# A change to a kernel

A Trainium2 kernel in Tile. Each change is traced through the code before it is run; then its result is given, and at the end why.

## The inputs

From the reference program:

~~~python
D_MODEL = 1024
BATCH = 1
SEQ = 256
DEPTH = 1
HEAD_DIM = 128
MOBA_HEADS = 6
MOBA_BLOCK = 256
MOBA_TOPK = 3
MOBA_QCHUNK = 32
GMLP_GROUPS = 6
GMLP_GROUP_DIM = 128
GMLP_CHUNK = 128
XATTN_HEADS = 4
MEM_LEN = 256
ROPE_THETA = 500000.0
ROT_DIM = HEAD_DIM // 4
EPS = 1e-6
A_WIDTH = MOBA_HEADS * HEAD_DIM
B_WIDTH = GMLP_GROUPS * GMLP_GROUP_DIM
C_WIDTH = XATTN_HEADS * HEAD_DIM
IN_SPLITS = (A_WIDTH, A_WIDTH, A_WIDTH, A_WIDTH, B_WIDTH, B_WIDTH, B_WIDTH, C_WIDTH, C_WIDTH, D_MODEL, D_MODEL, D_MODEL)
IN_WIDTH = 4 * A_WIDTH + 3 * B_WIDTH + 2 * C_WIDTH + 3 * D_MODEL
kernel_name = "hybrid_moba_gmlp_xattn_gated_layer"
_drawn_inputs = setup_inputs
def setup_inputs(seed: int = 0) -> dict:
    key = jax.random.key(seed)
    ks = jax.random.split(key, 16)
    f32 = jnp.float32
    def nrm(k, shape, fan_in):
        return jax.random.normal(k, shape, f32) * (fan_in ** -0.5)
    def gain(k, shape):
        return 1.0 + 0.1 * jax.random.normal(k, shape, f32)
    return {
        "x": jax.random.normal(ks[0], (BATCH, SEQ, D_MODEL), f32),
        "mem": jax.random.normal(ks[1], (BATCH, MEM_LEN, D_MODEL), f32),
        "norm_g": gain(ks[2], (DEPTH, D_MODEL)),
        "mem_norm_g": gain(ks[3], (DEPTH, D_MODEL)),
        "final_norm_g": gain(ks[4], (D_MODEL,)),
        "w_in": nrm(ks[5], (DEPTH, D_MODEL, IN_WIDTH), D_MODEL),
        "w_mem_kv": nrm(ks[6], (DEPTH, D_MODEL, 2 * C_WIDTH), D_MODEL),
        "gmlp_ln_g": gain(ks[7], (DEPTH, B_WIDTH)),
        "w_spatial": nrm(ks[8], (DEPTH, GMLP_GROUPS, GMLP_CHUNK, GMLP_CHUNK), GMLP_CHUNK),
        "b_spatial": gain(ks[9], (DEPTH, GMLP_GROUPS, GMLP_CHUNK)),
        "w_branch_a": nrm(ks[10], (DEPTH, A_WIDTH, D_MODEL), A_WIDTH),
        "w_branch_b": nrm(ks[11], (DEPTH, B_WIDTH, D_MODEL), B_WIDTH),
        "w_branch_c": nrm(ks[12], (DEPTH, C_WIDTH, D_MODEL), C_WIDTH),
        "w_out": nrm(ks[13], (DEPTH, D_MODEL, D_MODEL), D_MODEL),
    }
def setup_inputs(seed=0):
    import zlib
    import numpy as np
    out = dict(_drawn_inputs(seed))
    spreads = {}
    factors = {'mem_norm_g': 8.0, 'gmlp_ln_g': 2.676, 'b_spatial': 4.25}
    for name, (base, spread) in spreads.items():
        noise = np.random.default_rng([zlib.crc32(name.encode()), seed]).standard_normal(out[name].shape)
        drawn = base * np.exp(spread * noise) if base else spread * noise
        out[name] = __import__('jax').numpy.asarray(drawn.astype(out[name].dtype))
    for name, factor in factors.items():
        out[name] = (out[name] * factor).astype(out[name].dtype)
    return out
~~~

## The kernel

This version passes the check below. Parts that the changes do not touch are left out, as marked.

~~~python
from contextlib import ExitStack
import numpy as np
import concourse.bass as bass
import concourse.tile as tile
from concourse import mybir
from concourse._compat import with_exitstack
from concourse.masks import make_identity
F32 = mybir.dt.float32
F32R = mybir.dt.float32r
BF16 = mybir.dt.bfloat16
AF = mybir.ActivationFunctionType
OP = mybir.AluOpType
AX = mybir.AxisListType
PSUM = bass.MemoryType.PSUM
D = 1024
S = 256
KD = D // 128
HA, GB, HC = 6, 6, 4
AW, BW, CW = 768, 768, 512
EPS = 1e-6
SCALE = 128 ** -0.5
NEG = -3.0e38
CH = 1024
PIECE = 2 * CH
NG = 2 * KD
# ... lines 26 to 49 stand in the diff
TOK = ("vvb",)
HALVES = [("v", 0), ("k", 0), ("v", 1), ("k", 1), ("v", 2), ("k", 2), ("v", 3), ("k", 3), ("v", 4), ("k", 4), ("v", 5),
          ("k", 5), ("k", 6), ("k", 7), ("v", 6), ("v", 7)]
PLAN = plan()
PE, DVE, ACT, POOL, QUEUE = range(5)
class Units:
    def __init__(self, start, ahead, margin):
        self.t, self.ahead, self.margin = [start] * 5, ahead, margin
        self.todo, self.end, self.room = [], {}, 0.0
    def add(self, name, e, us, fn, after=(), first=False, wait=0.0, due=10 ** 6):
        self.todo.insert(0 if first else len(self.todo), (name, e, us, fn, tuple(after), wait, due))
    def chain(self, name, *parts, after=(), due=10 ** 6, first=False):
        for i, (e, us, fn) in enumerate(parts):
            n = name if i == len(parts) - 1 else f"{name}.{i}"
            self.add(n, e, us, fn, after, due=due[i] if isinstance(due, list) else due, first=first)
            after = [n]
    def run(self, e, us, ready=0.0):
        self.t[e] = max(self.t[e], ready) + us
        if e == POOL:
            self.t[DVE] += 0.4 * us
        return self.t[e]
    def ready(self, after):
        return max([self.end[a] for a in after], default=0.0) + 0.1
    def fits(self, u, i, pe, now):
        name, e, us, fn, after, wait, due = u
        if pe != (e == PE) or any(a not in self.end for a in after):
# ... lines 76 to 84 left out
    def slot(self, i, pe):
        now, u = self.t[PE], True
        while u:
# ... lines 88 to 90 left out
            if u:
                self.todo.remove(u)
                name, e, us, fn, after, wait, due = u
                at = self.ready(after)
                self.end[name] = (at if e is None else self.run(e, us, at)) + wait
                fn()
@with_exitstack
def tile_hybrid_layer(ctx: ExitStack, tc: tile.TileContext, mw, xT, mem, x, fin_g, ln_g, w, ws, w_sp, b_sp, rope, out):
    nc = tc.nc
    ctx.enter_context(tc.manual_schedule())
    const = ctx.enter_context(tc.tile_pool(name="const", bufs=1))
    act = ctx.enter_context(tc.tile_pool(name="act", bufs=1))
    wts = ctx.enter_context(tc.tile_pool(name="wts", bufs=1))
    work = ctx.enter_context(tc.tile_pool(name="work", bufs=2))
    psum = ctx.enter_context(tc.tile_pool(name="psum", bufs=1, space=PSUM))
    V = {}
    def slot_tile(name, shape, tag, dt=F32):
        V[name] = act.tile(shape, dt, name=name, tag=tag)
        return V[name]
# ... lines 110 to 113 left out
    def bank():
        return psum.tile([128, 512], F32, name="aux", tag="aux", bufs=4)
    def acc_bank():
        return psum.tile([128, 512], F32, name="acc", tag="acc", bufs=4)
# ... lines 118 to 122 left out
    raw, hi, lo = {}, {}, {}
    chunks = []
# ... lines 125 to 127 left out
        elif name in TOK:
            chunks += [("tok", name, g * 512, 2 * i) for i in range(4)]
        elif name in ("st", "br"):
# ... lines 131 to 136 left out
    at_br = {k[1:]: i for i, k in enumerate(chunks) if k[0] == "br"}
# ... lines 138 to 143 left out
        raw[j] = wts.tile([128, PIECE], F32, name="raw", tag="raw", bufs=RAW)
# ... lines 145 to 181 left out
    def split2(src, dh, dl):
        nc.scalar.activation(dh, src, AF.Copy)
        nc.vector.tensor_tensor(dl, src, dh.bitcast(F32), OP.subtract)
    XW = S + 512
    st = [act.tile([128, NG + 4 * XW], F32, name="st0", tag="p1"), act.tile([128, 4 * XW], F32, name="st1", tag="p2")]
    gain = st[0][:, 0:NG]
    gains = const.tile([128, NG], F32, name="gains")
    def st_k(k, a, b):
        o = (NG if k < 4 else 0) + (k % 4) * XW
        return st[k // 4][:, o + a:o + b]
    def load_st(queue, k, a, b):
        o = 0 if k < 4 else -NG - 4 * XW
        row, at = (NG + XW, 0) if k == 0 else (XW, 128 * (NG + k * XW))
# ... lines 195 to 197 left out
        queue.dma_start(st[k // 4][:, o + a:o + b], src)
    def mem_k(k):
        return st_k(k, 0, S)
    def load_wk(queue, k):
        src = bass.AP(tensor=w.tensor, offset=w.offset + (2 + k // 4) * 128 * PIECE + (k % 4) * 512,
                      ap=[[PIECE, 128], [1, 512]])
        queue.dma_start(raw[2 + k // 4][:, (k % 4) * 512:(k % 4) * 512 + 512], src)
    def load_x(parts=1):
        slot_tile("xk", [128, 2, D], "xr")
        for i in range(parts):
            rows = slice(2 * i // parts, 2 * (i + 1) // parts)
# ... lines 209 to 219 stand in the diff
    load_st(nc.sync, 0, 0, S + 256)
    load_st(nc.scalar, 0, S + 256, XW)
    for k in range(KD):
        if k:
            load_st(nc.sync, k, 0, XW)
        load_wk(nc.sync, k)
# ... lines 226 to 232 left out
    def load_mem():
        for t, g in enumerate(("och", "ocl")):
            slot_tile(f"mm{t}", [128, D], g)
            nc.sync.dma_start(V[f"mm{t}"], mem[:, t, :])
    ones = const.tile([128, 128], F32R, name="ones")
    eps = const.tile([128, 1], F32, name="eps")
    ident = const.tile([128, 128], F32, name="ident")
    make_identity(nc, ident)
    nc.gpsimd.memset(eps, EPS)
    nc.gpsimd.tensor_copy(ones, nc.const_aps.tensor(1.0, (128, 128), F32))
    nc.scalar.preload_act_table(AF.Sqrt)
    warm = nc.const_aps.tensor(1.0, (128, 512), BF16)
    wp = bank()
    for n in 8 * [512]:
        nc.tensor.matmul(wp[:, 0:n], warm[:, 0:128], warm[:, 0:n], start=True, stop=True)
    mh, ml = pair("m", "x2", KD)
    def join_pair(name, h):
        if h % 2 == 0:
            V["j" + name] = work.tile([128, 2, S], F32, name="jt", tag="jt", bufs=3)
        return V["j" + name]
    rstd = const.tile([128, 2], F32, name="rstd")
    rstm = const.tile([128, 2], F32, name="rstm")
    ssx = const.tile([128, 2], F32, name="ssx")
    ssm = const.tile([128, 2], F32, name="ssm")
    bc = {}
    def row_squares(src, acc):
        nc.scalar.activation(src, src, AF.Square, accum_out=acc)
    rts = const.tile([128, 4], F32, name="rts")
    def rms_rows(acc, dst, rt):
        return (ACT, 0.35, lambda: nc.scalar.activation(rt, acc, AF.Sqrt, bias=eps, scale=1.0 / D)), \
            (DVE, 0.2, lambda: nc.vector.reciprocal(dst, rt))
    def rms_diag(r, name):
        bc["d" + name] = dg = work.tile([128, 2, 2, 128], F32R, name="dg", tag="jt", bufs=3)
        for t in range(2):
            nc.vector.tensor_scalar(dg[:, 0, t, :], ident, r[:, t:t + 1], None, op0=OP.mult)
            nc.vector.scalar_tensor_tensor(dg[:, 1, t, :], ident, r[:, t:t + 1], dg[:, 0, t, :].bitcast(F32),
                                           op0=OP.mult, op1=OP.subtract)
    def rms_bcast(name):
        bc["p" + name] = bank()
        for i in range(2):
            nc.tensor.matmul(bc["p" + name][:, 0:S], ones, bc["d" + name][:, i].rearrange("p t s -> p (t s)"),
                             start=i == 0, stop=i == 1)
    def rms_out(name):
        bc[name] = work.tile([128, S], F32, name="bc", tag="ssq", bufs=1)
        nc.scalar.activation(bc[name], bc["p" + name][:, 0:S], AF.Copy)
    def rms_all(name, r):
        return (DVE, 1.2, lambda: rms_diag(r, name)), (PE, 0.24, lambda: rms_bcast(name)), \
            (ACT, 0.4, lambda: rms_out(name))
    def gain_hi(src, g, dh):
        nc.scalar.activation(dh, src, AF.Copy, scale=g)
    def gain_lo(src, g, dh, dl):
        nc.vector.scalar_tensor_tensor(dl, src, g, dh.bitcast(F32), op0=OP.mult, op1=OP.subtract)
    def split_mem(k, dve=False):
        g = gain[:, KD + k:KD + k + 1]
# ... lines 287 to 291 left out
    def weight_half(c, i):
        what, k = chunks[c][1 + i]
        return st_k(k, S, XW) if what == "v" else raw[2 + k // 4][:, (k % 4) * 512:(k % 4) * 512 + 512]
# ... lines 295 to 310 left out
    acc = {}
    U = Units(4.5, AHEAD, 0.8)
# ... lines 313 to 323 left out
    sig = {}
    def mm_tok(c):
        _, name, o, k0 = chunks[c]
        sh, sl = V["nh"], V["nl"]
# ... lines 328 to 345 left out
    def mm_mvk(c):
# ... lines 347 to 349 left out
        if c == 6:
            rms_bcast("x")
            U.end["xrms.1"] = U.t[PE]
            U.slot(6, False)
        for i, (what, k) in enumerate(chunks[c][1:]):
            wh, wl = (x[c][:, i * 512:(i + 1) * 512] for x in (hi, lo))
            if what == "v":
                parts = (((mh, wh, 0, 256), (mh, wh, 256, 512)) if k == 0 else ((mh, wh, 0, 512),)) \
                    + ((ml, wh, 0, 512), (mh, wl, 0, 512))
                for n, (src, wt, a, b) in enumerate(parts):
                    for t in range(2):
                        nc.tensor.matmul(acc["mv", 0][t][:, a:b], src[:, k, tsl(t)], wt[:, a:b], start=k + n == 0,
                                         stop=k == KD - 1 and n == len(parts) - 1)
            else:
                long = [(p, wh[:, hsl(h)], V["m"][:, k].rearrange("p a s -> p (a s)")) for h, p in enumerate(acc["mk"])]
                short = [(p[:, 0:S], wl[:, hsl(h)], mh[:, k, :]) for h, p in enumerate(acc["mk"])]
                for j, (p, wt, m) in enumerate(short + long if k == KD - 1 else long + short):
                    nc.tensor.matmul(p, wt, m, start=k == 0 and j < HC, stop=k == KD - 1 and j >= HC)
        if chunks[c][2] == ("k", KD - 1):
            for h in range(HC):
                join_half("mk", h, c, acc["mk"][h])
        if c == KD - 1:
            U.add("mve", ACT, 1.25, evict_mv, after=["mrow", f"c{c}"], first=True)
    def sums(i):
        n = V["xt"]
        a11, a12, a21, a22 = (n[:, 4 * k:4 * k + 4, tsl(t)] for t in range(2) for k in range(2))
        o, x, y, op = ((a22, a21, a22, OP.subtract), (a21, a11, a21, OP.subtract), (a11, a22, a11, OP.subtract),
                       (a12, a11, a12, OP.add))[i]
        nc.vector.tensor_tensor(o, x, y, op)
    def sums_hi(i):
        if i == 0:
            pair("s", "x2", KD)
        nc.scalar.activation(V["sh"][:, 4 * i:4 * i + 4, :], V["xt"][:, 4 * i:4 * i + 4, :], AF.Copy)
    def sums_lo(i):
        ks = slice(4 * i, 4 * i + 4)
# ... lines 385 to 390 stand in the diff
        sh, sl = V[src + "h"], V[src + "l"]
# ... lines 392 to 408 stand in the diff
                nc.tensor.matmul(p, x[:, k0 + k, tsl(t)], wt[c][:, a * 512:(a + 1) * 512],
# ... lines 410 to 416 stand in the diff
            U.end[f"p{g}{i}"] = U.run(ACT, 0.62, U.end[f"c{c}"])
            if i == 6:
                b = acc["st", g, "b"]
                later(f"c12{g}", DVE, 0.7, lambda: nc.vector.tensor_tensor(c12, b, c21, OP.subtract),
                      after=[f"p{g}6"], due=c + 2)
        elif i == 2:
            later(f"c11{g}", DVE, 0.7, lambda: nc.vector.tensor_tensor(c11, p, c11, OP.add), due=c + 2)
# ... lines 424 to 439 stand in the diff
    def evict_mv():
        cross_tile()
        slot_tile("mvl", [128, 2, CW], "ga", F32R)
        for t in range(2):
            p, f = acc["mv", 0][t], rstm[:, t:t + 1]
            h, l = V["cx"][:, 2, 2 * t:2 * t + 2, :].rearrange("p a b -> p (a b)"), V["mvl"][:, t, :]
# ... lines 446 to 462 stand in the diff
        p = acc_bank()
        pa, pb = p[:, 0:S], p[:, S:2 * S]
        long = [(p, hi[c][:, hsl(k)], src[:, k].rearrange("p a s -> p (a s)")) for k in range(KD)]
        short = [(pa, lo[c][:, hsl(k)], src[:, k, 0, :]) for k in range(KD)]
        passes = long[:-1] + short + long[-1:]
        for i, (o, wt, m) in enumerate(passes):
            nc.tensor.matmul(o, wt, m, start=i == 0, stop=i == len(passes) - 1)
        join_half(name, h, c, p)
    def join_half(name, h, c, p):
        pa, pb = p[:, 0:S], p[:, S:2 * S]
        def join(dst):
            if name == "mk":
                U.chain(f"mk{h}", (ACT, 0.4, lambda: nc.scalar.activation(dst, pa, AF.Copy)),
                        (DVE, 0.42, lambda: nc.vector.tensor_tensor(dst, dst, pb, OP.add)), after=[f"c{c + (h > 0)}"],
                        due=(7, 9, 9, 10)[h])
                return
            nc.scalar.activation(dst, pa, AF.Copy)
            U.end[f"e{c}{h}"] = U.run(ACT, 0.4, U.end[f"c{c}"])
            later(f"{name}{h}", DVE, 0.42, lambda: nc.vector.tensor_tensor(dst, dst, pb, OP.add), after=[f"e{c}{h}"],
                  due=c + 1)
        if name in ("q", "k"):
            if name == "q" and h == 0:
                slot_tile("qk", [128, HA, 2, S], "p1")
            join(V["qk"][:, h, int(name == "k"), :])
        elif name in ("qc", "mk"):
# ... lines 488 to 491 left out
            if h % 2:
                def high():
                    cross_tile()
                    if lows not in V:
                        slot_tile(lows, [128, HC, S], tag, F32R)
                    nc.scalar.activation(V["cx"][:, i, hs, :], tmp, AF.Copy)
                if i:
                    U.add(f"mkf{h}", DVE, 0.7, lambda: nc.vector.tensor_tensor(
                        tmp, tmp, bc["m"][:, None, :].to_broadcast([128, 2, S]), OP.mult),
                        after=[f"mk{h - 1}", f"mk{h}", "mrms"], first=True)
                U.chain(f"{name}l{h}", (ACT, 0.62, high),
                        (DVE, 0.7, lambda: sub_lo(V[lows][:, hs, :], tmp, V["cx"][:, i, hs, :])),
                        after=[f"mkf{h}"] if i else [f"qc{h - 1}", f"qc{h}"], first=True)
        elif name == "ub":
            if h == 0:
                slot_tile("ub", [128, GB, S], "ub")
            join(V["ub"][:, h, :])
        elif name in ("ga", "gc"):
            if h == 0:
                slot_tile(name, [128, HA if name == "ga" else HC, S], name)
            join(V[name][:, h, :])
        elif name == "gb":
            g = join_pair(name, h)
            join(g[:, h % 2, :])
            if h % 2:
                u = V["ub"][:, h - 1:h + 1, :]
                U.chain(f"gbs{h // 2}", (ACT, 0.62, lambda: nc.scalar.activation(g, g, AF.Silu)),
                        (DVE, 0.69, lambda: nc.vector.tensor_tensor(u, u, g, OP.mult)),
                        after=[f"gb{h - 1}", f"gb{h}", "exps"], due=c + 4)
    mask = const.tile([128, 256], F32, name="mask")
    def setup_consts():
        slot_tile("trig", [128, 2, S], "trig")
# ... lines 524 to 530 left out
    def load_lng():
        slot_tile("lng", [128, BW], "lng")
        nc.sync.dma_start(V["lng"], rows(ln_g, BW))
# ... lines 534 to 541 left out
    def load_bsb():
        slot_tile("bsb", [128, GB, 128], "lng")
        nc.sync.dma_start(V["bsb"].rearrange("p g t -> p (g t)"), rows(b_sp, BW))
    for name, at in (("x0", 14.0), ("x1", 17.0), ("xt0", 21.5), ("xt1", 24.0), ("mem", 33.5)):
        U.end["load_" + name] = at
    for t in range(2):
        U.add(f"xsq{t}", ACT, 1.25, lambda t=t: row_squares(V["xk"][:, t, :], ssx[:, t:t + 1]), after=[f"load_x{t}"],
              due=2 + t)
    U.chain("xrow", *rms_rows(ssx, rstd, rts[:, 0:2]), after=["xsq0", "xsq1"], due=3)
    U.add("xdiag", DVE, 1.2, lambda: rms_diag(rstd, "x"), after=["xrow"], due=3)
    def norm_k(k):
        z = V["xt"][:, k, :]
        nc.vector.scalar_tensor_tensor(z, z, gains[:, k:k + 1], bc["px"][:, 0:S], op0=OP.mult, op1=OP.mult)
    def norm_hi(i):
        if i == 0:
            pair("n", "n2", KD)
        nc.scalar.activation(V["nh"][:, 2 * i:2 * i + 2, :], V["xt"][:, 2 * i:2 * i + 2, :], AF.Copy)
    def norm_lo(i):
        ks = slice(2 * i, 2 * i + 2)
        sub_lo(V["nl"][:, ks, :], V["xt"][:, ks, :], V["nh"][:, ks, :])
    for k in range(KD):
        U.add(f"nm{k}", DVE, 0.42, lambda k=k: norm_k(k), after=["xrms.1", f"load_xt{k // 4}"] + ["s9"] * (k > 3), due=6 if k < 4 else 7)
# ... lines 564 to 573 stand in the diff
    U.chain("mrow", *rms_rows(ssm, rstm, rts[:, 2:4]), after=["msq0", "msq1"])
    U.add("consts", POOL, 1.3, setup_consts, after=["nx3"], wait=4.0)
    U.add("gmlp", None, 0, load_lng, after=["vvb.0"], wait=8.0)
    U.add("wsp", None, 0, load_wsp, after=["rout2"], wait=8.0)
    U.add("cut", POOL, 1.6, cut_wsp, after=["wsp"])
    U.add("bsb", None, 0, load_bsb, after=["lna0", "lna1"], wait=8.0)
    def load_fin():
        slot_tile("fing", [128, D], "ga")
        nc.sync.dma_start(V["fing"], rows(fin_g, D))
    def mid_tile():
        if "mid" not in V:
            slot_tile("mid", [128, HC, 512], "xr")
    def rope_move(r, back):
        mid_tile()
        rows = V["mid"][:, HC - 1, 0:S]
# ... lines 589 to 591 left out
    def rope_pair(r):
        x, sh = (V["mid"][:, HC - 1, i * S:i * S + S] for i in range(2))
        nc.vector.stream_shuffle(sh, x, [(i + 16) % 32 for i in range(32)])
        nc.vector.tensor_tensor(sh, sh, V["trig"][:, 1, :], OP.mult)
        nc.vector.tensor_tensor(x, x, V["trig"][:, 0, :], OP.mult)
        nc.vector.tensor_tensor(x, x, sh, OP.add)
# ... lines 598 to 645 left out
    def a_pT(h):
        p = ST["a", h][0]
        ST["ap", h] = bank()
        transpose4(ST["ap", h], [p[:, hsl(j)] for j in range(3)])
    def a_pT_out(h):
        ST["aT", h] = work.tile([128, 384], F32, name="pt", tag="pt1", bufs=2)
        nc.scalar.activation(ST["aT", h], ST["ap", h][:, 0:384], AF.Copy)
    def a_pv(h):
        p = ST["aT", h]
        ST["ao", h] = ps = bank()
        nc.tensor.matmul(ps[:, 0:S], V["va"][:, 0, hsl(h)], p[:, 0:S], start=True, stop=False)
        nc.tensor.matmul(ps[:, 128:256], V["va"][:, 1, hsl(h)], p[:, S:384], start=False, stop=True)
    def a_out(h):
        nc.scalar.activation(V["qk"][:, h, 0, :], ST["ao", h][:, 0:S], AF.Copy)
    def back(stage, n):
        n -= 3 if stage == "p" else 2
        return [] if n < 0 else [f"c{stage}{n}" if n < HC else f"a{stage}{n - HC}"]
    lst = const.tile([128, 2, 2], F32, name="lst")
    lrs = const.tile([128, 2], F32, name="lrs")
    lrt = const.tile([128, 2], F32, name="lrt")
    def ln_stats():
        for t in range(2):
            st = work.tile([128, 2, 6], F32, name="bst", tag="bst")
# ... lines 669 to 678 stand in the diff
        nc.vector.scalar_tensor_tensor(vb, vb, lst[:, t, 0:1], V["lng"], op0=OP.subtract, op1=OP.mult)
    def ln_scale(t):
        nc.scalar.activation(V["vb"][:, t, :], V["vb"][:, t, :], AF.Copy, scale=lrs[:, t:t + 1])
    def c_scores(h):
        cx = V["cx"]
        ST["cs", h] = ps = bank()
        for t in range(2):
            mm3(ps[:, t * S:(t + 1) * S], cx[:, 0, h, tsl(t)], V["qcl"][:, h, tsl(t)], cx[:, 1, h, :],
                V["mkl"][:, h, :], True, True)
    def c_max(h):
        ps = ST["cs", h]
        mx = work.tile([128, 2], F32, name="mx", tag="mx", bufs=3)
        nc.vector.tensor_reduce(mx, ps.rearrange("p (t k) -> p t k", t=2), axis=AX.X, op=OP.max)
        ST["cm", h] = (softmax_max(mx), (ps[:, 0:256], ps[:, 256:512]))
    def c_pT(h):
        p = ST["c", h][0]
        ST["cp", h] = bank()
        transpose4(ST["cp", h], [p[:, hsl(j)] for j in (0, 2, 1, 3)])
    def c_pT_out(h):
        ps = ST["cp", h]
        nc.scalar.activation(p_tiles("c", h, ps), ps, AF.Copy)
    def c_pv(h):
        _, pth, ptl = ST["cT", h]
        mv = V["cx"][:, 2].rearrange("p (t a) b -> p t (a b)", t=2)
        ST["co", h] = ps = bank()
        for m in range(2):
            ms = slice(m * S, (m + 1) * S)
            mm3(ps[:, 0:S], mv[:, m, hsl(h)], V["mvl"][:, m, hsl(h)], pth[:, ms], ptl[:, ms], m == 0, m == 1)
    def c_out(h):
# ... lines 708 to 710 left out
        nc.scalar.activation(V["oc"][:, h, :], ST["co", h][:, 0:S], AF.Copy)
    for h in range(HC):
        U.chain(f"cs{h}", (PE, 0.72, lambda h=h: c_scores(h)), (DVE, 0.9, lambda h=h: c_max(h)),
                (ACT, 1.15, lambda h=h: softmax_exp("c", h)),
                after=[f"qcl{h | 1}", f"mkl{h | 1}", "sqrts"] + back("p", h))
        U.chain(f"cn{h}", (DVE, 0.2, lambda h=h: softmax_sum("c", h)), (ACT, 0.85, lambda h=h: softmax_norm("c", h)),
                after=[f"cs{h}"])
        U.chain(f"cp{h}", (PE, 0.44, lambda h=h: c_pT(h)), (ACT, 0.62, lambda h=h: c_pT_out(h)), after=[f"cn{h}"] + back("v", h))
        U.chain(f"cv{h}", (DVE, 0.68, lambda h=h: p_lo("c", h, 512)), (PE, 0.72, lambda h=h: c_pv(h)),
                (ACT, 0.4, lambda h=h: c_out(h)), after=[f"cp{h}", "mvl0", "mvl1"])
    for h in range(HA):
        if h % 2 == 0:
            r = h // 2
            U.add(f"rin{r}", QUEUE, 1.6, lambda r=r: rope_move(r, False), wait=8.5,
                  after=[f"{n}{i}" for i in (h, h + 1) for n in "qk"] + ["consts"] + ([f"rout{r - 1}"] if r else []))
            U.add(f"rp{r}", DVE, 1.65, lambda r=r: rope_pair(r), after=[f"rin{r}"])
            U.add(f"rout{r}", QUEUE, 1.6, lambda r=r: rope_move(r, True), after=[f"rp{r}"], wait=6.5)
        U.chain(f"as{h}", (PE, 0.66, lambda h=h: a_scores(h)), (DVE, 0.9, lambda h=h: a_max(h)),
                (ACT, 1.0, lambda h=h: softmax_exp("a", h)), after=[f"rout{h // 2}", "sqrts"] + back("p", HC + h))
        U.chain(f"an{h}", (DVE, 0.2, lambda h=h: softmax_sum("a", h)), (ACT, 0.75, lambda h=h: softmax_norm("a", h)),
# ... lines 731 to 744 stand in the diff
        for a in range(2):
            g = 2 * i + a
            for t in range(2):
                nc.tensor.matmul(pv[:, a, t, :], V["vb"][:, t, hsl(g)], V["wsp"][:, g, :],
                                 start=True, stop=True)
    def mix_bias(i):
        pv = ST["mp", i].rearrange("p (g t s) -> p g t s", g=2, t=2)
        ST["mix", i] = tmp = work.tile([128, 2, 2, 128], F32, name="mt2", tag="p", bufs=3)
# ... lines 753 to 757 left out
    def two_split(name, views, after, due=10 ** 6):
        def hi_part():
            src, dh, _ = views()
            nc.scalar.activation(dh, src, AF.Copy)
# ... lines 762 to 764 left out
        U.chain(name, (ACT, 0.6, hi_part), (DVE, 0.68, lo_part), after=after, due=due)
    def alloc(*specs):
        def fn():
            for s in specs:
                slot_tile(*s)
        return fn
    def alloc_a():
        slot_tile("ah", [128, HA, S], "ga", F32R)
        low = slot_tile("al0", [128, 4, S], "gc", F32R), slot_tile("al1", [128, 2, S], "v1", F32R)
        V["al"] = [low[0][:, 0:2, :], low[0][:, 2:4, :], low[1]]
    U.add("oaTa", None, 0, alloc_a, after=["ga_0", "ga_1", "ga_2", "gc_0", "gc_1", f"av{HA - 1}"])
    last_st = max(c for c in range(n_br) if chunks[c][0] == "st")
# ... lines 777 to 785 stand in the diff
        U.chain(f"mix{i}", (PE, 0.82, lambda i=i: mix_unit(i)), (DVE, 0.85, lambda i=i: mix_bias(i)),
                after=["lna0", "lna1", "cut", "bsb"])
    for i in range(3):
        U.add(f"mg{i}", DVE, 0.69, lambda i=i: nc.vector.tensor_tensor(
            V["ub"][:, 2 * i:2 * i + 2, :].rearrange("p g s -> p (g s)"),
            V["ub"][:, 2 * i:2 * i + 2, :].rearrange("p g s -> p (g s)"),
            ST["mix", i].rearrange("p g t s -> p (g t s)"), OP.mult),
            after=[f"mix{i}", f"gbs{i}"], due=chunks.index(("fea", "gb", 2 * i + 1)) + 5)
    U.add("obTa", None, 0, alloc(("obh", [128, GB, S], "vb", F32R), ("obl", [128, GB, S], "v0", F32R)),
          after=["mix0", "mix1", "mix2"])
    for i in range(3):
        hs = slice(2 * i, 2 * i + 2)
        two_split(f"obT{i}", lambda hs=hs: (V["ub"][:, hs, :], V["obh"][:, hs, :], V["obl"][:, hs, :]),
                  [f"mg{i}", "obTa"], due=at_br[0, 3 + i] - 2)
# ... lines 800 to 806 stand in the diff
    BR = [("a", k) for k in range(HA)] + [("b", k) for k in range(GB)] + [("c", k) for k in range(HC)]
    def y_units(half, i, after):
        k = slice(4 * half + 2 * i, 4 * half + 2 * i + 2)
        def turn():
            ST["y", half, i] = bank()
            transpose4(ST["y", half, i], [sig[half][:, t, hsl(2 * i + a)] for a in range(2) for t in range(2)])
            split2(ST["y", half, i].rearrange("p (k s) -> p k s", k=2), V["yh"][:, k, :], V["yl"][:, k, :])
            U.run(DVE, 0.7, U.run(ACT, 0.62, U.t[PE]))
        U.add(f"yt{half}{i}", PE, 0.44, turn, after=after, due=10 ** 6 if half else at_br[1, 6])
    def mm_br(c):
        _, half, part = chunks[c]
        src = {"a": (V["ah"], None, HA, 0), "b": (V["obh"], V["obl"], GB, 2),
               "c": (V["och"], V["ocl"], HC, 4)}
        for i in range(2):
            br, k = BR[2 * part + i]
            sh, sl, n, gi = src[br]
            if k == 0:
                acc[br] = [acc_bank(), acc_bank()]
            for t in range(2):
                low = sl[:, k, tsl(t)] if sl is not None else V["al"][k // 2][:, k % 2, tsl(t)]
                mm3(acc[br][t], sh[:, k, tsl(t)], low, hi[c][:, i * 512:(i + 1) * 512],
                    lo[c][:, i * 512:(i + 1) * 512], k == 0, k == n - 1)
        if k == n - 1:
            for t in range(2):
                y, sg = (sig[g + half][:, t, :] for g in (0, gi))
                nc.vector.tensor_tensor(sg, acc[br][t], sg, OP.mult)
                if br != "a":
                    nc.vector.tensor_tensor(y, y, sg, OP.add)
                U.end[f"y{c}"] = U.run(DVE, 0.7 if br == "a" else 1.4, U.end[f"c{c}"])
            if br == "c":
                for i in range(2):
                    y_units(half, i, [f"y{c}", f"c{last_st}"])
    ss = const.tile([128, 2, 4], F32, name="ss")
    fb = const.tile([128, 4], F32, name="fb")
    def residual_parts():
        V["identr"] = work.tile([128, 128], F32R, name="identr", tag="ssq", bufs=1)
        nc.scalar.activation(V["identr"], ident, AF.Copy)
        V["xks"] = [work.tile([128, 256], F32R, name="xks", tag=g, bufs=2) for g in ("qh", "ql")]
        split2(V["xk"][:, 1, 768:D], *V["xks"])
    def mm_out(c, t, a=0, b=512):
        _, col, k0 = chunks[c]
        n = (col, t, a if (col, t) == (1, 1) else 0)
        last = n == (1, 1, 256)
        if n not in acc:
            acc[n] = bank() if last or not col else acc_bank()
            if last:
                for i, part in enumerate(V["xks"]):
                    nc.tensor.matmul(acc[n][:, a:b], V["identr"], part, start=i == 0, stop=False)
        for i in range(2):
            k = k0 + i
            mm3(acc[n][:, a:b], V["yh"][:, k, tsl(t)], V["yl"][:, k, tsl(t)],
                hi[c][:, i * 512 + a:i * 512 + b], lo[c][:, i * 512 + a:i * 512 + b], k == 0 and not last, k == KD - 1)
    def out_part(col, t, a, b, i):
        z = V["xk"][:, t, col * 512 + a:col * 512 + b]
        if (col, t, a) == (1, 1, 256):
            z = acc[col, t, a][:, a:b]
        else:
            nc.vector.tensor_tensor(z, acc[col, t, a][:, a:b], z, OP.add)
        jk = work.tile([128, 512], F32, name="jk", tag="p", bufs=3)
        nc.scalar.activation(jk[:, 0:b - a], z, AF.Square, accum_out=ss[:, t, i:i + 1])
    def out_gain(t, a, b):
        z = V["xk"][:, t, a:b]
        nc.gpsimd.tensor_tensor(z, z, V["fing"][:, a:b], OP.mult)
    def out_bias(t, n):
# ... lines 871 to 874 left out
        nc.vector.tensor_scalar(fb[:, t:t + 1], s, 1.0 / D, EPS, op0=OP.mult, op1=OP.add)
    def out_store(t, n):
        rt = work.tile([128, 1], F32, name="rt1", tag="rt1")
        nc.scalar.activation(rt, ss[:, t, n - 1:n], AF.Sqrt, bias=fb[:, t:t + 1], scale=1.0 / D)
        rf = work.tile([128, 1], F32, name="rf", tag="rf")
        nc.vector.reciprocal(rf, rt)
        z = V["xk"][:, t, :]
        last = acc[1, 1, 256][:, 256:512] if t else z[:, 768:D]
        nc.scalar.activation(z[:, 0:208], z[:, 0:208], AF.Copy, scale=rf)
        nc.vector.tensor_scalar(z[:, 208:512], z[:, 208:512], rf, None, op0=OP.mult)
        nc.sync.dma_start(out[:, t, 0:512], z[:, 0:512])
# ... lines 886 to 892 stand in the diff
            at = free[b] + 1
            dma.setdefault(at, []).append(form_step(*chunks[c][1:3]))
            ready[c // 2] = at
            free[b] = c + 2 - LEAD
    pace = lambda c: 5.0 + sum(SPAN.get(k[0], 2.73) for k in chunks[:c])
    for c, at in ready.items():
        ready[c] = pace(at) + (10.0 if chunks[2 * c][2] in (4, 5, 6, 7) else 6.0)
    for c in range(n_br + 4):
        now[0] = c
        if c == n_br:
            nc.scalar.preload_act_table(AF.Sqrt)
# ... lines 904 to 907 left out
        for fn, *args in dma.pop(c, []):
            fn(*args)
        U.room = sum(SPAN.get(k[0], 2.73) for k in chunks[c:c + LEAD])
        U.slot(c, False)
        if c in (7, 8):
            split_lo(2 * c - 6)
            U.end[f"s{2 * c - 6}"] = U.run(DVE, 1.23, U.t[ACT])
        for e in {5: (), 6: (), 7: (9,), 8: (11,)}.get(c, (s,) if s > 3 else ()):
            if chunks[e][0] == "st":
                raw[e // 2] = form_tile(buf(*chunks[e][1:3]))
                came = ready[e // 2]
# ... lines 919 to 949 left out
    assert not U.todo, [u[0] for u in U.todo]
# ... lines 951 to 953 left out
    for col in range(2):
# ... lines 955 to 974 left out
def kernel(x, mem, norm_g, mem_norm_g, final_norm_g, w_in, w_mem_kv, gmlp_ln_g, w_spatial, b_spatial,
# ... lines 976 to 978 left out
    def tr(a):
        return a[0].T.reshape(KD, 128, S).transpose(1, 0, 2)
    x, mem = np.asarray(x), np.asarray(mem)
    wi = np.asarray(w_in)[0]
    col = {}
    o = 0
    for nm, n in (("qa", AW), ("ka", AW), ("va", AW), ("ga", AW), ("ub", BW), ("vb", BW), ("gb", BW),
                  ("qc", CW), ("gc", CW), ("ma", D), ("mb", D), ("mc", D)):
        col[nm] = wi[:, o:o + n]
        o += n
    def tok(m):
        return m.reshape(2, 4, 128, 512).transpose(0, 2, 1, 3).reshape(-1)
    def fea(ms):
        r = np.stack([m.reshape(KD, 128, 128) for m in ms]).transpose(2, 0, 1, 3)
        return r.reshape(-1)
    wkv = np.asarray(w_mem_kv)[0]
# ... lines 995 to 1006 stand in the diff
        if name == "br":
            parts.append(br[g].reshape(-1))
        elif name == "mvk":
            parts += [tok(cols["mv"]), tok(cols["mk"])]
        elif name in TOK:
            parts.append(tok(cols[name][:, g * 512:(g + 1) * 512]))
        else:
            two.append(cols[name][:, g * 128:(g + 1) * 128])
# ... lines 1015 to 1017 left out
    w = np.concatenate(parts + [wo.reshape(-1)])
    gains = np.concatenate([np.asarray(norm_g)[0].reshape(KD, 128).T, np.asarray(mem_norm_g)[0].reshape(KD, 128).T],
                           axis=1)
    first = w[:2 * 128 * PIECE].reshape(2, 128, 4, 512).transpose(1, 0, 2, 3).reshape(128, KD, 512)
    mw = np.concatenate([tr(mem), first], axis=2)
    mw = [np.concatenate([gains, mw[:, 0]], axis=1)] + [mw[:, k] for k in range(1, KD)]
    pos = np.arange(S, dtype=np.float32)
    inv = (np.float32(500000.0) ** (-np.arange(0, 32, 2, dtype=np.float32) / np.float32(32))).astype(np.float32)
    ang = inv[:, None] * pos[None, :]
    cs, sn = np.cos(ang).astype(np.float32), np.sin(ang).astype(np.float32)
    rope = np.tile(np.stack([np.concatenate([cs, cs]), np.concatenate([-sn, sn])], axis=1), (4, 1, 1))
    arrays = {
        "mw": np.concatenate([a.reshape(-1) for a in mw]),
        "xT": np.ascontiguousarray(tr(x)),
        "mem": np.ascontiguousarray(mem[0].reshape(2, 128, D).transpose(1, 0, 2)),
# ... lines 1033 to 1051 left out
~~~

## The check

Each version is built for the chip and then run in the instruction-level simulator with its race detector on. The run must end, and the outputs must be finite and agree with the reference within bounds. A version can fail by a data race, a semaphore race, a deadlock, NaN or inf, wrong values, a read of memory that it has not written, or a refusal by the build. The simulator fills memory that was never written with NaN and refuses most reads of bytes that still belong to an earlier tile. Tile gives a tile its slot at its first write; tiles of one tag take their slots in the order in which the code first writes them, while other ready work may be reordered; a deadlock over slots is found when the kernel is built. The race detector takes semaphore waits and drains, with what follows from them, as order. Queue order serves between TensorE's matmuls and transposes, except in the row-tile case below; on another engine it does not order a compute instruction's write after an earlier compute instruction's read, whatever the distance. It also counts as data races, when nothing orders them, two engines on one PSUM bank and 32-partition quadrant, reads included; two matmuls from different row tiles of one tiling mode into one bank and quadrant; and two Pool instructions in which different Q7 cores both read or both write the same 16 partitions, the cores being counted from each operand's start partition. A wait on an engine's compute instruction covers its earlier compute instructions. Most reads of SBUF or PSUM bytes last written under another tensor's name are refused, padding included.

## Change 1, to the kernel above

~~~diff
--- before.py
+++ after.py
@@ -26,24 +26,23 @@
 SPAN = {"fea": 2.78, "st": 1.365}
 AHEAD = 1.2
 ORDER = (1, 2, 5, 3, 6, 7, 4)
-FAST = 3
+FAST = 4
 def plan():
-    p = [("mvk", 0)] + [("vvb", g) for g in range(3)]
-    p += [("qc", h) for h in range(HC)]
+    p = [("mvk", 0), ("vvb", 0)]
     st = [("st", (g, i)) for g in range(FAST) for i in ORDER]
-    late = st[15:]
-    del st[15:]
-    for what in ("q0", "", "q1", "", "q2", "", "q3", "", "q4", "ub0", "", "q5", "", "gc0", "", "gc2", "ub2", "",
-                 "ub4", "", "ga0", "", "ga2", "", "ga4", "", "gb0", "", "gb2", "", "gb4", ""):
+    late = st[21:]
+    del st[21:]
+    for what in ("qc0", "", "qc2", "", "q0", "q1", "", "q2", "", "q3", "", "q4", "", "q5", "", "", "ub0", "",
+                 "gc0", "", "gc2", "", "ub2", "", "ub4", "", "ga0", "", "", "ga2", "", "ga4", "", "gb0", "", "gb2", "", "gb4", "", ""):
         if not what:
             p.append(st.pop(0))
-        elif what[0] == "q":
+        elif what[0] == "q" and what[1] != "c":
             p += [("q", int(what[1])), ("k", int(what[1]))]
         else:
             p += [(what[:2], int(what[2]) + i) for i in range(2)]
     assert not st, len(st)
     br = [("br", (h, i)) for h, i in ((0, 0), (0, 1), (0, 2), (1, 0), (1, 1), (1, 2), (0, 3), (1, 3))]
-    for piece, n in zip(br, (1, 1, 1, 1, 1, 1, 0, 0)):
+    for piece, n in zip(br, (1, 1, 1, 1, 1, 1, 1, 0)):
         p += [piece] + late[:n]
         del late[:n]
     return p
@@ -209,11 +208,11 @@
             nc.sync.dma_start(V["xk"][:, rows, :], x[:, rows, :])
     def load_x_row(t):
         if t == 0:
-            slot_tile("xk", [128, 2, D], "xr")
+            slot_tile("xk", [128, 2, D], "mr")
         nc.sync.dma_start(V["xk"][:, t, :], x[:, t, :])
     def load_xt(i):
         if i == 0:
-            slot_tile("xt", [128, KD, S], "mr")
+            slot_tile("xt", [128, KD, S], "xr")
         nc.sync.dma_start(V["xt"][:, 4 * i:4 * i + 4, :], xT[:, 4 * i:4 * i + 4, :])
     raw_alloc(2)
     raw_alloc(3)
@@ -385,6 +384,8 @@
         sub_lo(V["sl"][:, ks, :], V["xt"][:, ks, :], V["sh"][:, ks, :])
     TOKENS = {1: ("n", 0, 0), 2: ("n", 4, 0), 3: ("s", 4, 0), 4: ("n", 4, 1), 5: ("s", 4, 1), 6: ("s", 0, 0),
               7: ("s", 0, 1)}
+    def v_block(o, t):
+        return V["vb"][:, t, 0:512] if o else V["va"][:, t, 256:768]
     def mm_st(c):
         _, g, i, half = chunks[c]
         src, k0, t = TOKENS[i]
@@ -392,17 +393,17 @@
         key = ("st", g, "a" if i in (1, 6, 7, 4) else "b")
         first = half == 0 and i in (1, 2, 5)
         if first:
-            acc[key] = acc_bank() if g < 2 else bank()
+            acc[key] = acc_bank() if g < 3 else bank()
         p = acc[key]
         if i == 1 and half == 0:
-            if g == 0:
+            if g == 1:
                 for o in range(2):
                     slot_tile(f"sig{o}", [128, 2, 512], f"sg{o}")
                     sig[o] = V[f"sig{o}"]
-            else:
-                t2 = slot_tile(f"sigs{g}", [128, 2, 2, 512], ("p2", "p1")[g - 1])
+            elif g:
+                t2 = slot_tile(f"sigs{g}", [128, 2, 2, 512], ("p2", "p1")[g - 2])
                 for o in range(2):
-                    sig[2 * g + o] = t2[:, o]
+                    sig[2 * g - 2 + o] = t2[:, o]
         for a in range(2):
             k = 2 * half + a
             for j, (x, wt) in enumerate(((sh, hi), (sh, lo), (sl, hi))):
@@ -410,7 +411,8 @@
                                  start=first and a + j == 0, stop=half == 1 and a + j == 3, skip_group_check=True)
         if half == 0:
             return
-        c11, c21, c12, c22 = (sig[2 * g + o][:, t, :] for o in ((0, 1) if g < 2 else (1, 0)) for t in range(2))
+        c11, c21, c12, c22 = ((sig[2 * g - 2 + o][:, t, :] if g else v_block(o, t))
+                              for o in ((0, 1) if g < 3 else (1, 0)) for t in range(2))
         if i in (1, 5, 6, 4):
             dst = {1: c11, 5: c22, 6: c21, 4: c21}[i]
             nc.scalar.activation(dst, p, AF.Copy)
@@ -424,16 +426,16 @@
         elif i == 7:
             later(f"c22{g}", DVE, 0.7, lambda: nc.vector.tensor_tensor(c22, c22, p, OP.subtract), due=c + 1)
         def gate(o, after, due):
-            y = sig[2 * g + o]
+            y = sig[2 * g - 2 + o]
             U.add(f"sgm{g}{o}", ACT, 1.1, lambda: nc.scalar.activation(y, y, AF.Sigmoid), after=["silu"] + after, due=due)
-        if g == 2 and i == 7:
-            gate(0, ["c122", "c222"], at_br[0, 7])
-        elif g == 2 and i == 4:
-            gate(1, ["c112", "p24"], at_br[1, 7])
+        if g == 3 and i == 7:
+            gate(0, ["c123", "c223"], at_br[0, 7])
+        elif g == 3 and i == 4:
+            gate(1, ["c113", "p34"], at_br[1, 7])
             pair("y", "n2", KD)
-        elif i == 4:
+        elif g and i == 4:
             for o in range(2):
-                gate(o, [f"c11{g}", f"c12{g}", f"c22{g}", f"p{g}4"], at_br[o, 2 + 3 * g] - o)
+                gate(o, [f"c11{g}", f"c12{g}", f"c22{g}", f"p{g}4"], at_br[o, 3 * g - 1] - o)
     def cross_tile():
         if "cx" not in V:
             slot_tile("cx", [128, 3, HC, S], "p2", F32R)
@@ -446,17 +448,13 @@
             nc.scalar.activation(h, p, AF.Copy, scale=f)
             later(f"mvl{t}", DVE, 0.7, scaled_lo, l, p, f, h, due=now[0] + 2)
     def evict_v(c, o):
-        if o == 0:
-            slot_tile("va", [128, 2, AW], "v0")
-            slot_tile("vb", [128, 2, BW], "vb")
+        slot_tile("va", [128, 2, AW], "v0")
+        slot_tile("vb", [128, 2, BW], "vb")
         for t in range(2):
             p = acc["vvb", o][t]
-            n = max(0, min(512, AW - o))
-            if n:
-                nc.scalar.activation(V["va"][:, t, o:o + n], p[:, 0:n], AF.Copy)
-            if n < 512:
-                nc.scalar.activation(V["vb"][:, t, o + n - AW:o + 512 - AW], p[:, n:512], AF.Copy)
-            U.end[f"vvb.{o}"] = U.run(ACT, 0.75, U.end[f"c{c}"])
+            nc.scalar.activation(V["va"][:, t, 0:256], p[:, 0:256], AF.Copy)
+            nc.scalar.activation(V["vb"][:, t, 512:768], p[:, 256:512], AF.Copy)
+            U.end[f"vvb.{o}"] = U.run(ACT, 0.8, U.end[f"c{c}"])
     def mm_fea(c):
         _, name, h = chunks[c]
         src = V["n"]
@@ -564,10 +562,10 @@
     for i in range(KD // 2):
         U.chain(f"nx{i}", (ACT, 0.62, lambda i=i: norm_hi(i)), (DVE, 0.7, lambda i=i: norm_lo(i)),
                 after=[f"nm{2 * i}", f"nm{2 * i + 1}"] + ["s11"] * (i == 3), due=(6, 6, 8, 9)[i])
-    U.chain("sum", *[(DVE, 0.69, lambda i=i: sums(i)) for i in range(4)], after=["nx3", "c13"], due=24)
+    U.chain("sum", *[(DVE, 0.69, lambda i=i: sums(i)) for i in range(4)], after=["nx3", "c13"], due=17)
     for i in range(2):
         U.chain(f"sx{i}", (ACT, 1.05, lambda i=i: sums_hi(i)), (DVE, 1.28, lambda i=i: sums_lo(i)), after=["sum"],
-                due=26 + i)
+                due=20 - i)
     for t in range(2):
         U.add(f"msq{t}", ACT, 1.25, lambda t=t: row_squares(V[f"mm{t}"], ssm[:, t:t + 1]),
               after=["load_mem"])
@@ -669,10 +667,11 @@
             for i in range(2):
                 nc.vector.bn_stats(st[:, i, :], V["vb"][:, t, 384 * i:384 * (i + 1)])
             nc.vector.bn_aggr(lst[:, t, :], st)
-    U.chain("lnr", (DVE, 2.4, ln_stats),
-            (ACT, 0.3, lambda: nc.scalar.activation(lrt, lst[:, :, 1], AF.Sqrt, bias=eps, scale=1.0)),
-            (DVE, 0.2, lambda: nc.vector.reciprocal(lrs, lrt)), after=["vvb.1024"])
-    U.add("sqrts", None, 0, lambda: None, after=["lnr", "mrow"])
+    U.add("lns", DVE, 2.4, ln_stats, after=["vvb.0", "c120", "c220"])
+    HEADS = [f"as{h}" for h in range(HA)] + [f"cs{h}" for h in range(HC)]
+    U.chain("lnr", (ACT, 1.6, lambda: nc.scalar.activation(lrt, lst[:, :, 1], AF.Sqrt, bias=eps, scale=1.0)),
+            (DVE, 0.2, lambda: nc.vector.reciprocal(lrs, lrt)), after=["lns"] + HEADS)
+    U.add("sqrts", None, 0, lambda: None, after=["mrow"])
     U.chain("mrms", *rms_all("m", rstm), after=["mrow"])
     def ln_centre(t):
         vb = V["vb"][:, t, :]
@@ -731,14 +730,14 @@
                 after=[f"as{h}"])
         U.chain(f"ap{h}", (PE, 0.33, lambda h=h: a_pT(h)), (ACT, 0.52, lambda h=h: a_pT_out(h)),
                 after=[f"an{h}"] + back("v", HC + h))
-        U.chain(f"av{h}", (PE, 0.66, lambda h=h: a_pv(h)), (ACT, 0.4, lambda h=h: a_out(h)), after=[f"ap{h}"])
-    U.add("exps", ACT, 1.4, lambda: nc.scalar.preload_act_table(AF.Silu), after=[f"as{h}" for h in range(HA)] + [f"cs{h}" for h in range(HC)])
+        U.chain(f"av{h}", (PE, 0.66, lambda h=h: a_pv(h)), (ACT, 0.4, lambda h=h: a_out(h)), after=[f"ap{h}", "c110", "p04"])
+    U.add("exps", ACT, 1.4, lambda: nc.scalar.preload_act_table(AF.Silu), after=["lnr"])
     for name, n in (("gc", HC), ("ga", HA)):
         U.add(name + "s", ACT, n * 0.25, lambda name=name: nc.scalar.activation(V[name], V[name], AF.Silu),
               after=["exps"] + [f"{name}{i}" for i in range(n)])
     U.add("silu", ACT, 1.4, lambda: nc.scalar.preload_act_table(AF.Sigmoid), after=["gcs", "gas"] + [f"gbs{i}" for i in range(GB // 2)])
     for t in range(2):
-        U.chain(f"lna{t}", (DVE, 1.0, lambda t=t: ln_centre(t)), (ACT, 0.9, lambda t=t: ln_scale(t)), after=["lnr", "gmlp", f"as{HA - 1}.0"])
+        U.chain(f"lna{t}", (DVE, 1.0, lambda t=t: ln_centre(t)), (ACT, 0.9, lambda t=t: ln_scale(t)), after=["lnr", "gmlp"])
     def mix_unit(i):
         ST["mp", i] = p = bank()
         pv = p.rearrange("p (g t s) -> p g t s", g=2, t=2)
@@ -777,9 +776,9 @@
     for i in range(3):
         hs = slice(2 * i, 2 * i + 2)
         U.add(f"ga_{i}", DVE, 0.69, lambda hs=hs: gate_unit(V["qk"][:, hs, 0, :], V["ga"][:, hs, :]),
-              after=[f"av{2 * i}", f"av{2 * i + 1}", "gas"], due=chunks.index(("st", 2, 1, 0)) - 8)
+              after=[f"av{2 * i}", f"av{2 * i + 1}", "gas"], due=chunks.index(("st", 3, 1, 0)) - 8)
         two_split(f"oaT{i}", lambda i=i, hs=hs: (V["qk"][:, hs, 0, :], V["ah"][:, hs, :], V["al"][i]),
-                  [f"ga_{i}", "oaTa"], due=chunks.index(("st", 2, 1, 0)) - 6 + i)
+                  [f"ga_{i}", "oaTa"], due=chunks.index(("st", 3, 1, 0)) - 6 + i)
     U.add("ocTa", None, 0, alloc(("och", [128, HC, S], "och", F32R), ("ocl", [128, HC, S], "ocl", F32R)),
           after=[f"cs{h}" for h in range(HC)])
     for i in range(3):
@@ -800,7 +799,7 @@
     for i in range(2):
         hs = slice(2 * i, 2 * i + 2)
         U.add(f"gc_{i}", DVE, 0.69, lambda hs=hs: gate_unit(V["oc"][:, hs, :], V["gc"][:, hs, :]),
-              after=[f"cv{2 * i}", f"cv{2 * i + 1}", "gcs"], due=chunks.index(("st", 2, 1, 0)) - 8)
+              after=[f"cv{2 * i}", f"cv{2 * i + 1}", "gcs"], due=chunks.index(("st", 3, 1, 0)) - 8)
         two_split(f"ocT{i}", lambda hs=hs: (V["oc"][:, hs, :], V["och"][:, hs, :], V["ocl"][:, hs, :]),
                   [f"gc_{i}", "ocTa"], due=at_br[0, 6] - 2)
     U.add("fin", None, 0, load_fin, after=[f"c{at_br[1, 2]}"], wait=8.0)
@@ -886,7 +885,7 @@
         nc.scalar.activation(z[:, 512:768], z[:, 512:768], AF.Copy, scale=rf)
         nc.vector.scalar_tensor_tensor(z[:, 768:D], last, rf, V["fing"][:, 768:D], op0=OP.mult, op1=OP.mult)
         nc.sync.dma_start(out[:, t, 512:D], z[:, 512:D])
-    dma, ready, free = {}, {}, [13, 19]
+    dma, ready, free = {}, {}, [6, 9]
     for c in range(n_br):
         if chunks[c][0] == "st" and chunks[c][3] == 0:
             b = buf(*chunks[c][1:3])
@@ -995,12 +994,12 @@
     br = np.concatenate([np.asarray(w_branch_a)[0], np.asarray(w_branch_b)[0], np.asarray(w_branch_c)[0]], axis=0)
     br = br.reshape(4, 4, 128, 2, 512).transpose(3, 0, 2, 1, 4)
     wo = np.asarray(w_out)[0].reshape(2, 4, 128, 2, 512).transpose(0, 3, 2, 1, 4)
-    cols = {"vvb": np.concatenate([col["va"], col["vb"]], axis=1), "q": col["qa"], "k": col["ka"], "ub": col["ub"],
+    cols = {"vvb": np.concatenate([col["va"][:, :256], col["vb"][:, 512:]], axis=1), "q": col["qa"], "k": col["ka"], "ub": col["ub"],
             "ga": col["ga"], "gb": col["gb"], "qc": col["qc"], "gc": col["gc"], "mk": wkv[:, :CW], "mv": wkv[:, CW:],
-            "st": np.concatenate([col["ma"], col["mb"], col["mc"]], axis=1)}
+            "st": np.concatenate([col["va"][:, 256:], col["vb"][:, :512], col["ma"], col["mb"], col["mc"]], axis=1)}
     parts, two = [], []
     ws = np.stack([tok(cols["st"][:, (2 * g + n) * 512:(2 * g + n + 1) * 512]).reshape(2, -1)[k]
-                   for g in range(FAST) for k in range(2) for n in ((0, 1) if g < 2 else (1, 0))])
+                   for g in range(FAST) for k in range(2) for n in ((0, 1) if g < 3 else (1, 0))])
     for name, g in PLAN:
         if name == "st":
             continue
~~~

### Trace

1. The hunks in order:
   - Plan: `FAST = 4`, one `vvb` piece, 21 early `st` pieces and 7 late ones.
   - `load_x_row` and `load_xt`: `xk` goes to tag `mr`, `xt` to `xr`.
   - `mm_st`: new `v_block`; `acc_bank()` for `g < 3`; `sig` indices become `2 * g - 2 + o`; gates are renumbered.
   - `evict_v`: copies 256 columns to `va` and 256 to `vb`.
   - `sum`, `sx`: new due values.
   - Layer norm: `lns` separate, `lnr` after all heads, `sqrts` after `mrow` only.
   - `av` gains `c110`, `p04`; `exps` follows `lnr`; `lna` loses one name.
   - Dues: `("st", 3, 1, 0)`; `free` becomes `[6, 9]`.
   - Host: `cols["vvb"]`, `cols["st"]` and the `ws` order.

2. Plan count. Four groups of seven make 28; `del st[21:]` leaves 21. The blanks are one each after qc0, qc2, q1, q2, q3, q4 (6), two after q5 (8), one each after ub0, gc0, gc2, ub2, ub4 (13), two after ga0 (15), one each after ga2, ga4, gb0, gb2 (19), two after gb4 (21). `assert not st` holds. The late seven meet `(1, 1, 1, 1, 1, 1, 1, 0)`, sum 7. `"qc0"` takes the else branch and gives `("qc", 0)`, `("qc", 1)`; all four qc heads appear once.

3. Chunk numbers, two per `st` piece: mvk 0–7, vvb 8–11, qc0/qc1 12–13, st(0,1) 14–15, qc2/qc3 16–17, st(0,2) 18–19, q0 k0 q1 k1 20–23, st(0,5) 24–25, q2 k2 26–27, st(0,3) 28–29, then st(0,6) 32–33, st(0,7) 36–37, st(0,4) 40–41, st(1,1) 42–43. st(2,1) is 68–69, st(2,4) is 90–91, br(0,0) is 92–93, st(3,1) 94–95, st(3,4) 118–119, and `n_br` is 122. Pieces start on even chunks, so `e // 2` stays valid.

4. Do the columns agree between host and chip? `cols["st"]` is 512 of va from 256, 512 of vb from 0, then 3072 gate columns: 4096, eight blocks of 512. Group 0 takes blocks 0 and 1; `v_block(0)` is `va[:, t, 256:768]`, `v_block(1)` is `vb[:, t, 0:512]`. The `vvb` piece holds `va[:, :256]` and `vb[:, 512:]`, and the two copies put `p[:, 0:256]` and `p[:, 256:512]` there. All 768 columns of both tiles are written.

5. Gate numbering: g=1 gives sig 0, 1; g=2 gives 2, 3; g=3 gives 4, 5, with the o order reversed for g=3 in both host and `mm_st`. `mm_br` reads `sig[g + half]` with offsets 0, 2, 4, that is ma, mb, mc. `("p2", "p1")[g - 2]` keeps the earlier tags. `at_br[o, 3 * g - 1]` gives parts 2 and 5, the former ones. This agrees.

6. Are `va`, `vb` allocated before group 0 writes? `evict_v` belongs to the vvb accumulation ending at chunk 11; the first product is evicted in chunk 15. The lines of `mm_tok` that call it are left out, so the call's exact place is unseen.

7. Does a reader get columns too early? `c11, c21, c12, c22` iterate o, then t: c11 and c21 are va rows 0 and 1, c12 and c22 vb rows. `ln_stats` reads all of vb; `lns` waits on `"vvb.0", "c120", "c220"`. `a_pv` reads all of va; `av` waits on `"c110", "p04"`, and c21's last write is the ACT copy at i=4, whose name is `p04`. Both sets are complete. Tile also tracks the same bytes, since these are views of one tile.

8. Name collision: chunk names are `c{n}`, and Strassen names such as `c110` look the same. Chunk 110 is reached long after av. `c113` comes from st(3,2) at chunk 99 with due 101, before chunk 113; its gate is added at 119. `c123` comes from chunk 111 with due 113, and chunk 123 is later. No early release follows from an overwritten name.

9. PSUM. A group holds its "a" bank from i=1 to i=4 and a "b" bank from i=5 to i=6; i=2's bank is free once c11 is added. Two of four `acc` banks remain for fea heads, as one group follows another. Group 2 is finished at chunk 91; br begins at 92 with two `acc` banks per branch, while group 3 uses `aux`. The Trainium skill's page on PSUM says a first matmul clears the written-bits of its whole bank; each accumulation in `mm_st` has its own bank, and `start=first and a + j == 0` starts each once.

10. Swapped tags. `xk` is 2·1024 and `xt` 8·256 fp32 words: 8 KiB each, no growth. `xr` now carries xt, then `mid`, then the later `xk` of `load_x`, still tagged `xr`. Could `mid` be written while xt is still to be read? xt's last reader is `sums_lo`, with dues 20 and 19. `rin0` needs q0, k0, q1, k1; k1 is chunk 23 and its join has due 24. The sums are therefore emitted first by their dues. `mr` is freed by `row_squares` at dues 2 and 3, earlier than xt freed it; its later users are not printed.

11. `due=20 - i`: sx1 (k 4–7) is due at 19, sx0 at 20, while `pair("s", "x2", KD)` runs only in `sums_hi(0)`. Would sx1 run first and miss `V["sh"]`? Both wait on the same `sum`, and sx0 is first in `todo`. The selection (lines 76–84, 88–90) is left out; `sum`, due at 17, leaves two chunks before any forced choice, so list order would ordinarily take sx0. This remains a risk, not a finding. The first use of s is st(0,5), chunk 24, with `("s", 4, 1)`; both halves are due by then. Product i=6 uses s 0–3 at chunk 32.

12. `x2`: mh and ml are last read in chunk 7; `sum` also waits on `c13`, so `s` follows. sums write xt in place only after nx3, the last reader of the unsummed values.

13. Scheduling cycle? `lnr` waits on `lns` and all `as`, `cs`; these wait on `sqrts` (now `mrow`), rout and the chunks, not on lnr. `exps` follows `lnr`; `gcs`, `gas`, `gbs` follow `exps`; `silu` follows them; lna, mix and obT follow lnr. The graph has no loop. `HEADS` is only a list of names, resolved at run time. The square root is now placed between the exp and silu phases, with 1.6 µs for the table load; ScalarE function sets need loads before use, which the build places.

14. Shared slots later: sigs2 in `p2` begins at chunk 69, against 59 before, so cx has more room. sigs3 in `p1` begins at 95, with qk's last units due by 86 to 90. `obl` in `v0` follows mix; av precedes `ga_` with due 86, obT0 is due at 95.

15. `free = [6, 9]` starts the formed-weight buffers earlier. Their tags and `form_step` are among the lines left out, so no conflict can be shown or excluded.

16. Weighing: columns, names, products, banks and dependencies agree. The riskiest new access is `ln_stats` and `a_pv` reading Strassen-written columns, closed by `after=["vvb.0", "c120", "c220"]` and `"c110", "p04"`. The residual risks are the reversed `sx` due and the earlier formed buffers, which would most likely show as a build failure or a slot deadlock. The forecast is a pass.

Verdict before the run: it passes the check (chance of passing: 66 in 100).

### Result

The version deadlocked.

~~~text
DeadlockException: Deadlock detected!
Tile jt_569 (needed by I-570, InstActivation from kernel.py::477) is waiting for a slot of tag 'jt' (without tag= or offset=, a tile's tag is its name) of pool 'work' (bufs=3); all of that tag's slots are held by jt_340, jt_341, jt_491.
Tile raw_637 (needed by I-638, InstDMACopy from kernel.py::146) is waiting for a slot of tag 'raw' (without tag= or offset=, a tile's tag is its name) of pool 'wts' (bufs=3); all of that tag's slots are held by raw_424, raw_522, raw_606.
If the tiles on a line above must be live at the same time, raise bufs= for their tag or give some of them another tag.
  line 1046, in kernel: with tile.TileContext(nc) as tc:
~~~

## Trying a fix

`jt` has three slots. `jt_340` and `jt_341`, numbered consecutively, are the two `mk` pairs of chunk 7; `jt_491` and `jt_569` are then the `qc0` and `qc2` pairs. I-570 is line 477's ACT copy of `qc2`. `qcl1` frees a `qc` pair; `mkl1` or `mkl3`, behind `mrms`, an `mk` pair. None was issued first, having no due. The new plan moves `qc` from chunks 20-23 to 12, 13, 16, 17. The `raw` line likely follows. A repair must issue `qcl1` before chunk 17 and keep `dg`, also `jt`, from joining three live pairs. `qcl` likely shares a tag with `mm0` or `mm1`, so `mrow` goes first. By `due=20 - i`, `sx1` can precede `sx0`, which alone allocates `sh`: step 11's risk, mended too.

~~~diff
--- before.py
+++ after.py
@@ -377,5 +377,5 @@
         nc.vector.tensor_tensor(o, x, y, op)
     def sums_hi(i):
-        if i == 0:
+        if "sh" not in V:
             pair("s", "x2", KD)
         nc.scalar.activation(V["sh"][:, 4 * i:4 * i + 4, :], V["xt"][:, 4 * i:4 * i + 4, :], AF.Copy)
@@ -500,5 +500,6 @@
                 U.chain(f"{name}l{h}", (ACT, 0.62, high),
                         (DVE, 0.7, lambda: sub_lo(V[lows][:, hs, :], tmp, V["cx"][:, i, hs, :])),
-                        after=[f"mkf{h}"] if i else [f"qc{h - 1}", f"qc{h}"], first=True)
+                        after=[f"mkf{h}"] if i else [f"qc{h - 1}", f"qc{h}", "mrow"], first=True,
+                        due=10 ** 6 if i else c + 2)
         elif name == "ub":
             if h == 0:
@@ -569,6 +570,6 @@
     for t in range(2):
         U.add(f"msq{t}", ACT, 1.25, lambda t=t: row_squares(V[f"mm{t}"], ssm[:, t:t + 1]),
-              after=["load_mem"])
-    U.chain("mrow", *rms_rows(ssm, rstm, rts[:, 2:4]), after=["msq0", "msq1"])
+              after=["load_mem"], due=12 + t)
+    U.chain("mrow", *rms_rows(ssm, rstm, rts[:, 2:4]), after=["msq0", "msq1"], due=14)
     U.add("consts", POOL, 1.3, setup_consts, after=["nx3"], wait=4.0)
     U.add("gmlp", None, 0, load_lng, after=["vvb.0"], wait=8.0)
@@ -673,5 +674,5 @@
             (DVE, 0.2, lambda: nc.vector.reciprocal(lrs, lrt)), after=["lns"] + HEADS)
     U.add("sqrts", None, 0, lambda: None, after=["mrow"])
-    U.chain("mrms", *rms_all("m", rstm), after=["mrow"])
+    U.chain("mrms", *rms_all("m", rstm), after=["mrow", "qcl3"])
     def ln_centre(t):
         vb = V["vb"][:, t, :]
~~~

`mrow` is due at 14 and `qcl1` at 15, so the `qc0` pair should be released before chunk 17. `qcl3` precedes `mrms`, so `dg` meets only the two `mk` pairs and `jt` needs no fourth slot. Whichever of `sx0` and `sx1` comes first now allocates `sh`. The later `mkl` moves the `cs` heads back, and another slot deadlock, in the swapped tags or formed buffers, may have been hidden. This leaves a pass slightly better than even. Chance of passing: 54 in 100.

The patched version passed the check.

The run confirms that the patched version builds and passes; it was not run on a chip. It cures the fault. It gives up the overlap of `mrms` with the `qc` splits. No run tested one hunk alone, and the tag shared with `mm0` or `mm1` is a guess at left-out lines. "the two `mk` pairs of chunk 7" is false: half `("k", 7)` ends chunk 6. "A repair must issue `qcl1` before chunk 17" is too strong, and the bound is chunk 16, where I-570 first writes the `qc2` pair: freeing an `mk` pair before that copy, or a further `jt` slot, would also let the `qc2` pair be written. `mkf` and `mkl` still lack a due.

## Why change 1 failed

The rule comes from the message: a tile's first write waits while all slots of its tag are held, so whatever frees a slot must be able to run without waiting on that write. Here it could only come from units that the scheduler was free to leave for later; the second part of `qcl1` is a VectorE subtract, and, emitted after I-570, it likely stood behind the VectorE add of `qc2`'s join, which waits for I-570.

Before the change the same `bufs=3` stood, but three `vvb` pieces, 12 chunks, stood between the memory product and the first `qc` head. That left time for the splits to be emitted, though nothing ordered them.

On a chip. The build stops while the instructions are being ordered, so no program exists and nothing reaches a chip.

The trace in hindsight. No step visited `tag="jt", bufs=3`. Step 2 stopped at "all four qc heads appear once", and step 3 placed them without comparing their old chunks or asking which tiles were still live. Step 13 then concluded "The graph has no loop": it tested only the `after` names and assumed that slots add no edges. Two `mk` pairs and two `qc` pairs make four tiles for three slots, and `dg` of `"m"` makes five. Apart from the `join_pair` call for `qc` and `mk`, likely in the left-out lines 488 to 491, that was printed, as was the missing due on the `qcl` chain.

Step 16 named "a slot deadlock", but for the reversed `sx` due and the formed-weight buffers, neither of which the message shows.

The reversed `sx` due of step 11 did not fail here: a first `sums_hi(1)` would have stopped on the missing `V["sh"]` while the code was being emitted, whereas the message comes from ordering at the `TileContext`. The patched version does not have that risk.

To carry over. When a reordered plan moves a producer earlier, list for each pool tag it writes the tiles still live then, and which later unit frees each, against `bufs`. A unit without a due may be emitted after the write that needs its slot.
